# A change to a kernel

A Trainium2 kernel in raw Bass. Each change is traced through the code before it is run; then its result is given, and at the end why.

## The inputs

From the reference program:

~~~python
D_MODEL = 1024
BATCH = 1
SEQ = 512
DEPTH = 2
DEC_BATCH = 1
DEC_SEQ = 64
PAST_LEN = 512
CHUNK = 64
NORM_EPS = 1e-6
GLA_HEADS = 4
GLA_DV = D_MODEL // 2 // GLA_HEADS
GLA_DK = GLA_DV // 2
GLA_K = GLA_HEADS * GLA_DK
GLA_V = GLA_HEADS * GLA_DV
GLA_LR = 16
GLA_GATE_NORMALIZER = 16.0
RWKV_N = 64
RWKV_C = D_MODEL // 2
RWKV_HEADS = RWKV_C // RWKV_N
RWKV_W_LR = 64
RWKV_A_LR = 64
RWKV_G_LR = 128
RWKV_GN_EPS = 64e-5
GLA_COLS = 2 * GLA_K + 2 * GLA_V + GLA_LR
RWKV_COLS = 3 * RWKV_C + RWKV_W_LR + RWKV_A_LR + RWKV_G_LR
IN_COLS = GLA_COLS + RWKV_COLS
MIX_WIDTH = GLA_V + RWKV_C
D_FF = 2816
CONV_W = 3
kernel_name = 'hymba_gla_rwkv7_convffn_stream_step'
_drawn_inputs = setup_inputs
def setup_inputs(seed: int = 0) -> dict:
    key = jax.random.key(seed)
    ks = jax.random.split(key, 30)
    f32 = jnp.float32
    def nrm(k, shape, s):
        return jax.random.normal(k, shape, f32) * s
    return {
        'x_prompt': nrm(ks[0], (BATCH, SEQ, D_MODEL), 1.0),
        'x_sample': nrm(ks[1], (DEC_BATCH, DEC_SEQ, D_MODEL), 1.0),
        'state_gla': nrm(ks[2], (DEPTH, DEC_BATCH, GLA_HEADS, GLA_DK, GLA_DV), 0.1),
        'state_rwkv': nrm(ks[3], (DEPTH, DEC_BATCH, RWKV_HEADS, RWKV_N, RWKV_N), 0.1),
        'state_rwkv_shift': nrm(ks[4], (DEPTH, DEC_BATCH, RWKV_COLS), 1.0),
        'cache_ffn_conv': nrm(ks[5], (DEPTH, DEC_BATCH, CONV_W - 1, D_FF), 1.0),
        'norm_mix': 1.0 + nrm(ks[6], (DEPTH, D_MODEL), 0.02),
        'w_in': nrm(ks[7], (DEPTH, D_MODEL, IN_COLS), D_MODEL ** -0.5),
        'gla_gate_w2': nrm(ks[8], (DEPTH, GLA_LR, GLA_K), GLA_LR ** -0.5),
        'gla_gate_b': nrm(ks[9], (DEPTH, GLA_K), 0.1),
        'gla_norm_w': 1.0 + nrm(ks[10], (DEPTH, GLA_DV), 0.02),
        'rwkv_mu': jax.random.uniform(ks[11], (DEPTH, RWKV_COLS), f32),
        'rwkv_w0': nrm(ks[12], (DEPTH, RWKV_C), 0.5),
        'rwkv_w2': nrm(ks[13], (DEPTH, RWKV_W_LR, RWKV_C), 0.1),
        'rwkv_a0': nrm(ks[14], (DEPTH, RWKV_C), 0.1),
        'rwkv_a2': nrm(ks[15], (DEPTH, RWKV_A_LR, RWKV_C), 0.1),
        'rwkv_g2': nrm(ks[16], (DEPTH, RWKV_G_LR, RWKV_C), RWKV_G_LR ** -0.5),
        'rwkv_k_k': 0.85 + nrm(ks[17], (DEPTH, RWKV_C), 0.05),
        'rwkv_k_a': 1.0 + nrm(ks[18], (DEPTH, RWKV_C), 0.05),
        'rwkv_r_k': nrm(ks[19], (DEPTH, RWKV_HEADS, RWKV_N), 0.1),
        'rwkv_ln_w': 1.0 + nrm(ks[20], (DEPTH, RWKV_C), 0.02),
        'rwkv_ln_b': nrm(ks[21], (DEPTH, RWKV_C), 0.01),
        'w_out': nrm(ks[22], (DEPTH, MIX_WIDTH, D_MODEL), MIX_WIDTH ** -0.5),
        'norm_ffn': 1.0 + nrm(ks[23], (DEPTH, D_MODEL), 0.02),
        'ffn_w_up': nrm(ks[24], (DEPTH, D_MODEL, 2 * D_FF), D_MODEL ** -0.5),
        'ffn_conv_w': nrm(ks[25], (DEPTH, CONV_W, D_FF), CONV_W ** -0.5),
        'ffn_conv_b': nrm(ks[26], (DEPTH, D_FF), 0.01),
        'ffn_w_down': nrm(ks[27], (DEPTH, D_FF, D_MODEL), D_FF ** -0.5),
        'norm_final': 1.0 + nrm(ks[28], (D_MODEL,), 0.02),
    }
def setup_inputs(seed=0):
    import zlib
    import numpy as np
    out = dict(_drawn_inputs(seed))
    spreads = {}
    factors = {'gla_norm_w': 4.079,
     'rwkv_k_k': 14.052,
     'rwkv_ln_w': 5.299,
     'rwkv_ln_b': 21.455,
     'ffn_conv_b': 6.909,
     'norm_final': 7.498}
    for name, (base, spread) in spreads.items():
        noise = np.random.default_rng([zlib.crc32(name.encode()), seed]).standard_normal(out[name].shape)
        drawn = base * np.exp(spread * noise) if base else spread * noise
        out[name] = __import__('jax').numpy.asarray(drawn.astype(out[name].dtype))
    for name, factor in factors.items():
        out[name] = (out[name] * factor).astype(out[name].dtype)
    return out
~~~

## The kernel

This version passes the check below. Parts that the changes do not touch are left out, as marked.

~~~python
from contextlib import ExitStack
import concourse.bass as bass
from concourse import mybir
F32 = mybir.dt.float32
F32R = mybir.dt.float32r
BF16 = mybir.dt.bfloat16
ALU = mybir.AluOpType
ACT = mybir.ActivationFunctionType
P = 128
D = 1024
SEQ = 512
DEC = 64
DEPTH = 2
TOK = SEQ + DEC
C = 64
HT = TOK // 2
NCH = TOK // C
# ... lines 18 to 22 left out
NP = RC // P
GLA_COLS = 2 * GK + 2 * GV + 16
RWKV_COLS = 3 * RC + 256
RT = RWKV_COLS // P
# ... lines 27 to 66 left out
PRE_DV = ["zc", "zg", "lr", "kk0", "kk1", "cum0", "kk2", "cum1", "kk3", "cum2", "cum3", "nl0", "nm0", "nl1", "nm1", "mx0",
          "nl2", "nm2", "mx1", "ka0", "k0", "nl3", "nm3", "mx2", "ka1", "k1", "mx3", "ka2", "k2", "ka3", "k3", "z0", "az0", "z1", "az1",
          "nk0", "b0", "rk0", "bt0", "kt0", "at0", "rt0", "pl0", "nk1", "b1", "rk1", "bt1", "kt1",
          "at1", "rt1", "pl1", "nk2", "b2", "cg0", "cg1", "sc0", "sc1", "rk2", "bv0", "bt2", "kt2",
          "at2", "rt2", "pl2", "nk3", "bv1", "b3", "rk3", "bt3", "kt3", "at3", "rt3", "pl3",
          "qe0", "ke0", "el0", "bv2", "qe1", "ke1", "el1", "bv3"]
F_DV = ["pad", "l0", "l1", "c1", "c2", "h0", "h1", "hl"]
def turn(s, l, pair):
    return l * PAIRS_OF_LAYER + pair
PE_F = ["gram", "tok", "L1A", "L1B", "L2A", "L2B", "L3A", "L3B", "L4A", "L4B", "L5A", "L5B"]
AC_F = ["tok", "L1A", "L1B", "L2A", "L2B", "L3A", "L3B", "L4A", "L4B"]
DV_F = ["E", "D", "MA", "MB", "L2A", "L2B", "L3A", "L3B", "L4A", "L4B", "L5A", "L5B"]
PO_F = ["TA", "TB"]
PO_S = ["bv", "kv"]
PE_B = ["Zc", "Z", "Yc", "Z1", "Z2", "U", "S"]
AC_B = ["Zc", "Yc", "Z1", "U"]
DV_B = ["Z", "W", "Sa", "St"]
DV_A = ["Y"]
PE_G = ["scores", "tok", "out", "state"]
AC_G = ["tok", "oE", "oO"]
# ... lines 87 to 93 left out
O_AT = {0: 0, 2: 1, 4: 2, 6: 3, 7: 4}
Y_AT = {2: 0, 4: 1, 6: 2, 7: 3}
N_Y = len(Y_AT)
STATS = ["o0", "m0", "o1", "v0", "m1", "o2", "v1", "m2", "o3", "v2", "v3"]
LAST = NCH - 1
# ... lines 99 to 101 left out
def program(nc, x_prompt, x_sample, state_gla, state_rwkv, state_rwkv_shift, cache_ffn_conv,
# ... lines 103 to 106 left out
    with ExitStack() as ctx:
        def sb(name, shape, dt=F32, scope=ctx):
            return scope.enter_context(nc.sbuf_tensor(name, shape, dt))
        def sem(name):
            return ctx.enter_context(nc.semaphore(name))
# ... lines 112 to 154 left out
        staged = flat[:, 0:3 * NP * C].rearrange("p (a h t) -> p a h t", a=3, h=NP)
# ... lines 156 to 172 left out
        tok = [cut([P, 2, 3, 2, C]) for _ in range(2)]
        DET = [cut([P, 2, 2, 3, C]) for _ in range(2)]
# ... lines 175 to 205 left out
        RW = sb("RW", [P, RT + 2 * NP, TOK])
        R, KK, KA = RW[:, 0:RT], RW[:, RT:RT + NP], RW[:, RT + NP:RT + 2 * NP]
# ... lines 208 to 213 left out
        PS = [ctx.enter_context(nc.psum_tensor(f"ps{i}", [P, 1024], F32)) for i in range(4)]
        def bank(b):
            return PS[b // 2][:, 512 * (b % 2):512 * (b % 2) + 512]
        gr = [bank(0), bank(1)]
        tk = [bank(2), bank(3)]
# ... lines 219 to 229 left out
        def pair3(ap, n=C):
            return ap.rearrange("p (a b) -> p a b", b=n)
# ... lines 232 to 259 left out
        n_hi = sem("n_hi")
        n_lo = sem("n_lo")
        r_scaled, r_own, r_pad, r_out = sem("r_scaled"), sem("r_own"), sem("r_pad"), sem("r_out")
        silu_done = sem("silu_done")
        pre_pe = sem("pre_pe")
        pre_act = sem("pre_act")
        pre_dve = sem("pre_dve")
        st_pe = sem("st_pe")
        st_dve = sem("st_dve")
        pe_f, ac_f, dv_f, po_f = sem("pe_f"), sem("ac_f"), sem("dv_f"), sem("po_f")
        pe_b, ac_b, dv_b, dv_a = sem("pe_b"), sem("ac_b"), sem("dv_b"), sem("dv_a")
        pe_g, ac_g, dv_g = sem("pe_g"), sem("ac_g"), sem("dv_g")
        pe_y, ac_y, dv_c, dv_y, po_y = sem("pe_y"), sem("ac_y"), sem("dv_c"), sem("dv_y"), sem("po_y")
        pe_e, ac_e, dv_e, o_last = sem("pe_e"), sem("ac_e"), sem("dv_e"), sem("o_last")
        po_b = sem("po_b")
        po_s = sem("po_s")
        ac_r, dv_r = sem("ac_r"), sem("dv_r")
        pe_o, ac_o, dv_o, po_o = sem("pe_o"), sem("ac_o"), sem("dv_o"), sem("po_o")
        mo_hi, mo_lo, my_hi, my_lo = sem("mo_hi"), sem("mo_lo"), sem("my_hi"), sem("my_lo")
# ... lines 279 to 287 left out
        def pre(order, l, name):
            return l * len(order) + order.index(name) + 1
        def nth(order, n, name):
            return n * len(order) + order.index(name) + 1
# ... lines 292 to 299 left out
        def _(sp):
            def load(s, k, dst, src):
                sp.wait_ge(w_lo[s], k)
                sp.dma_start(dst, src).then_inc(w_loaded[s], 16)
# ... lines 304 to 306 left out
            def x_block(b):
                t0, w = BLOCKS[b]
                src = x_sample[0] if b == 0 else x_prompt[0, t0 - DEC:t0 - DEC + w, :]
                sp.dma_start(xin[0:w, b, :], src).then_inc(x_loaded[b], 16)
# ... lines 311 to 316 left out
            for l in range(0, DEPTH):
                def rows(name, src):
                    t, o, n = (rows_a, *ROWS_A[name]) if name in ROWS_A else (rows_b, *ROWS_B[name])
                    sp.dma_start(t[o:o + n, :], src).then_inc(rows_loaded, 16)
# ... lines 321 to 404 left out
        def _(po):
            e = nc.gpsimd
            n = 0
            def const(ins):
# ... lines 409 to 411 left out
                po.wait_ge(consts, n)
# ... lines 413 to 447 left out
            def split(s, k, width):
                po.wait_ge(w_hi[s], k + 1)
                e.tensor_tensor(wlo[s][:, 0:width], raw[s][:, 0:width], whi[s][:, 0:width].bitcast(F32),
                                ALU.subtract).then_inc(w_lo[s], 1)
            def spare_split(k):
                po.wait_ge(w_hi[0], k + 1)
# ... lines 454 to 457 left out
            po.wait_ge(w_lo[0], 1)
# ... lines 459 to 461 left out
            for l in range(0, DEPTH):
                def bonus_rest(p):
                    po.wait_ge(pre_act, pre(PRE_AC, l, f"bi{p}"))
# ... lines 465 to 467 left out
                for it in range(1 if l == 0 else 0, RT // 2):
                    for s in range(2):
                        split(s, turn(s, l, PAIRS["rwkv"] + it), KT * P)
                for it in range(0, GT // 2):
                    for s in range(2):
# ... lines 473 to 478 stand in the diff
                    n = l * NCH + j
                    for X, N in ((0, "A"), (1, "B")):
                        po.wait_ge(dv_f, nth(DV_F, n, "E"))
                        e.tensor_tensor(DET[1][:, X, :, 1, :], DET[0][:, X, :, 0, :],
                                        ident2[:, :].unsqueeze(1).broadcast_to([P, 2, C]), ALU.add).then_inc(po_f, 1)
                def group(g):
                    c0, w = GROUPS[g][0] * C, GROUPS[g][1] * C
                    return l * len(GROUPS) + g, slice(c0, c0 + w)
                def finish_o(g):
                    m, cc = group(g)
                    po.wait_ge(silu_done, (l + 1) * NP)
                    po.wait_ge(dv_o, l * len(GROUPS) + g + 1)
                    e.tensor_tensor(G[:, 4:8, cc], G[:, 4:8, cc], G[:, 8:12, cc], ALU.mult).then_inc(po_o, 1)
                def finish_y(g):
                    m, cc = l * N_Y + g, group(g)[1]
                    po.wait_ge(pre_act, pre(PRE_AC, l, "g3"))
                    po.wait_ge(dv_y, nth(DV_Y, m, "yn3"))
# ... lines 496 to 511 stand in the diff
                        stage(i + 2)
                    if i >= 1 and i % 2 == 1:
                        finish_o(i // 2)
                        if i >= 3:
                            finish_y(i // 2 - 1)
# ... lines 517 to 529 left out
        def _(pe):
# ... lines 531 to 555 left out
            def dense(s, k, hi, lo, kts, ready=None, first=0, step=1, spare=False):
                pe.wait_ge(w_lo[s], k + 1)
                pe.wait_ge(psum_free[s], k)
                for kt in range(kts):
                    if ready is not None:
                        pe.wait_ge(ready, first + step * (kt + 1))
# ... lines 562 to 590 left out
            for l in range(0, DEPTH):
# ... lines 592 to 601 left out
                def act(name):
                    pe.wait_ge(pre_act, pre(PRE_AC, l, name))
                def dve(name):
                    pe.wait_ge(pre_dve, pre(PRE_DV, l, name))
# ... lines 606 to 677 left out
                HEADS = (slice(0, C), slice(C, 2 * C))
                def all_four(X):
                    for hp in range(2):
                        for q in range(2):
                            yield hp, q, 2 * X + q, HEADS[hp], HEADS[q]
                def front(sem_, order, j, name):
                    pe.wait_ge(sem_, nth(order, l * NCH + j, name))
                back = glas = front
                def gram(j):
                    cc = bass.ds(j * C, C)
                    if j > 0:
                        front(dv_f, DV_F, j - 1, "L5B")
                    if j > 0 and j != 2:
                        back(ac_b, AC_B, j - 1, "Zc")
                    for X in range(2):
                        for b in range(2):
                            at = (2 * X + b) * P
                            for hp, q, p, own, tok_half in all_four(X):
                                src = R[own, 4 + p, cc] if b else KA[own, p, cc]
                                e.matmul(gr[hp][tok_half, at:at + P], src, RW[own, p:p + RT + 1:RT, cc], start=True, stop=True)
                        for hp, q, p, own, tok_half in all_four(X):
                            mm = e.matmul(tk[hp][tok_half, 384 + X * C:384 + (X + 1) * C], KK[own, p, cc], KA[own, p, cc],
                                          start=True, stop=True)
                    mm.then_inc(pe_f, 1)
                def tokens(j):
                    front(po_s, PO_S, j, "kv")
                    front(dv_f, DV_F, j, "D")
                    for a in range(3):
                        for X in range(2):
                            mm = e.transpose(tk[X][:, a * P:(a + 1) * P],
                                             staged[:, a, 2 * X:2 * X + 2, :].rearrange("p q t -> p (q t)"), ident[:, :])
# ... lines 709 to 735 stand in the diff
                        for X in range(2):
                            n = 2 * hp + X
                            yield n, hp, X, out[:, n * C:(n + 1) * C]
                def carried(i):
                    cc = bass.ds(i * C, C)
                    front(ac_f, AC_F, i, "L4B")
# ... lines 742 to 745 left out
                    for X in range(2):
                        for hp, q, p, own, tok_half in all_four(X):
                            mm = e.matmul(gr[hp][tok_half, X * C:(X + 1) * C], KK[own, p, cc], St[own, p, :],
                                          start=True, stop=True)
                    mm.then_inc(pe_b, 1)
                def carried_y(i):
                    cc = bass.ds(i * C, C)
                    glas(dv_g, DV_G, i, "Sa")
                    if i > 0:
                        back(dv_a, DV_A, i - 1, "Y")
                    for p in range(NP):
                        for h in HEADS:
                            mm = e.matmul(gb[h, p * C:(p + 1) * C], St[h, p, :], R[h, p, cc], start=True, stop=True)
                    mm.then_inc(pe_b, 1)
                def solve_z(i):
                    front(ac_f, AC_F, i, "tok")
                    front(dv_f, DV_F, i, "MB")
                    glas(ac_g, AC_G, i, "oE")
                    if i > 0:
                        back(dv_a, DV_A, i - 1, "Y")
                    for n, hp, X, o in solved(zb):
                        for h in HEADS:
                            mm = e.matmul(o[h], EK[i % 2][h, hp, X, 1, C:2 * C], tok[i % 2][h, X, 2, hp, :],
                                          start=True, stop=True)
                    mm.then_inc(pe_b, 2 if i == 1 else 1)
                def solve_z1(i):
                    back(dv_b, DV_B, i, "Z")
                    front(dv_f, DV_F, i, "L5B")
                    for n, hp, X, o in solved(zb[:, 256:512]):
                        for h in HEADS:
                            mm = e.matmul(o[h], Tf[i % 2][h, n, :], Z[h, n, :], start=True, stop=True)
                    mm.then_inc(pe_b, 2 if i == 1 else 1)
                def solve_z2(i):
                    back(ac_b, AC_B, i, "Z1")
                    for n, hp, X, o in solved(zb):
                        for h in HEADS:
                            mm = e.matmul(o[h], EK[i % 2][h, hp, X, 0, C:2 * C], Z1[h, n, :], start=True, stop=True)
                    mm.then_inc(pe_b, 1)
                def solve_u(i):
                    back(dv_b, DV_B, i, "W")
                    for n, hp, X, o in solved(zb[:, 256:512]):
                        for h in HEADS:
# ... lines 788 to 895 left out
                def chunk_mean(i, out, src):
                    return e.matmul(pair3(out), mean64[:, :], src, start=True, stop=True).then_inc(pe_e, 1)
# ... lines 898 to 902 left out
                for i in range(-1, LAST):
                    j = i + 1
                    po_, py = O_AT.get(i), Y_AT.get(i)
# ... lines 906 to 1003 left out
                for h in range(HALVES):
                    for it in range(0, FT):
                        for s in range(2):
                            first = h == 0 and it == 0 and s == 0
# ... lines 1008 to 1012 left out
                    for it in range(0, KT // 2):
                        for s in range(2):
                            first = it == 0 and s == 0
# ... lines 1016 to 1043 left out
        def _(ac):
# ... lines 1045 to 1067 left out
            def added(l, pair, c, width, after, rows=False, ready=False):
                for k in range(KT):
# ... lines 1070 to 1075 left out
                    if c is not None:
# ... lines 1077 to 1079 left out
                        else:
                            square(c, k)
                            e.activation(xg[:, k, :], x[:, k, :], ACT.Copy, scale=gain(c, k)).then_inc(n_t, 1)
# ... lines 1083 to 1086 left out
                    if rows and k == 2:
                        ac.wait_ge(rows_turned, l + 1)
                        ac.wait_ge(stored, l * 64)
                        e.activation(rowout[0:2 * RT, 0, :], PS[3][0:2 * RT, 0:P], ACT.Copy).then_inc(rows_copied, 1)
# ... lines 1091 to 1115 left out
            e.activation(nrs[:, :], PS[2][:, 0:TOK], ACT.Copy).then_inc(n_rs, 2)
            for l in range(0, DEPTH):
                def pe_(name):
                    ac.wait_ge(pre_pe, pre(PRE_PE, l, name))
                def dve(name):
                    ac.wait_ge(pre_dve, pre(PRE_DV, l, name))
                def mine(name):
                    ac.wait_ge(pre_act, pre(PRE_AC, l, name))
                def cells(ap):
                    return ap.rearrange("p (c t) -> p c t", t=CP)[:, :, 1:CP]
                def decays(p):
                    if p == 0:
                        dve("cum3")
                    e.activation(pair3(T[p][:, 0:TOK]), cells(cum[:, p, :]), ACT.Exp, scale=KAPPA).then_inc(pre_act, 1)
                    mine(f"pi{p}")
                    e.activation(cum[:, p, :], cum[:, p, :], ACT.Exp, scale=-KAPPA).then_inc(pre_act, 1)
                def round_rows(p, ready, name, free):
# ... lines 1133 to 1138 left out
                    for b, part in enumerate("hi"):
                        e.activation(rest_hi[b], G[:, 8 + p, b * HT:(b + 1) * HT], ACT.Copy).then_inc(pre_act, 1)
# ... lines 1141 to 1144 left out
                for t in range(0, RT):
# ... lines 1146 to 1153 left out
                    e.activation(T[2 + s][:, 0:TOK], T[s][:, 1:1 + TOK], ACT.Copy, scale=one_mu[:, j:j + 1]).then_inc(r_own, 1)
                    e.activation(last_rows[:, :, j:j + 1], T[s][:, 64:TOK + 1:SEQ].unsqueeze(2), ACT.Copy).then_inc(r_own, 1)
# ... lines 1156 to 1161 left out
                    if 3 <= t < 7:
# ... lines 1163 to 1169 left out
                        e.activation(KA[:, p, :], PS[3][:, 0:TOK], ACT.Sigmoid, bias=pcol("a0", p)).then_inc(pre_act, 1)
# ... lines 1171 to 1188 left out
                def copy_gate(p):
                    dve(f"pl{p}")
                    pe_(f"g{p}")
                    e.activation(gate[:, p, :], PS[3][:, 0:TOK], ACT.Copy).then_inc(pre_act, 1)
# ... lines 1193 to 1195 left out
                for t in range(0, GT):
# ... lines 1197 to 1212 left out
                    if t in (4, 5):
                        q = t - 4
                        dve(f"sc{q}")
                        e.activation(pair3(Ei[:, q, :]), cells(cg[:, q, :]), ACT.Exp, scale=-1.0 / 16).then_inc(pre_act, 1)
# ... lines 1217 to 1226 left out
                    if t == 10:
                        bonus_bias(2)
                bonus_bias(3)
                copy_gate(3)
                def step(sem_, order, j, name):
                    ac.wait_ge(sem_, nth(order, l * NCH + j, name))
                def copy_tokens(j):
                    step(pe_f, PE_F, j, "tok")
                    e.activation(tok[j % 2].rearrange("p x a h t -> p x (a h t)"),
# ... lines 1236 to 1246 stand in the diff
                        e.activation(Zc.rearrange("p (h x) t -> p h (x t)", h=2),
                                     PS[0].rearrange("p (h n) -> p h n", h=2)[:, :, 0:2 * C], ACT.Copy).then_inc(ac_b, 1)
                def copy_carried_y(i):
                    if i != 1:
                        step(pe_b, PE_B, i, "Yc")
                        e.activation(Yc[:, :, :], pair3(gb[:, 0:4 * C]), ACT.Copy).then_inc(ac_b, 1)
                def copy_back(i, name, dst, src):
                    step(pe_b, PE_B, i, name)
                    e.activation(dst, pair3(src), ACT.Copy).then_inc(ac_b, 3 if i == 1 and name == "Z1" else 1)
                def group(g):
                    c0, w = GROUPS[g][0] * C, GROUPS[g][1] * C
                    return l * len(GROUPS) + g, slice(c0, c0 + w), w
                def square_o(g):
# ... lines 1260 to 1262 left out
                    for q in ("oE", "oO"):
                        ac.wait_ge(ac_g, nth(AC_G, l * NCH + sum(GROUPS[g]) - 1, q))
# ... lines 1265 to 1282 left out
                def round_stat(name):
# ... lines 1284 to 1289 left out
                    if kind == "m":
                        ac.wait_ge(dv_a, nth(DV_A, l * NCH + sum(GROUPS[g]) - 1, "Y"))
# ... lines 1292 to 1295 left out
                    for b in range(2):
                        src = R[:, 2 * b:2 * b + 2, cc] if kind == "m" else \
                            pair3(SQ[:, int(kind == "o"), b * 2 * w:(b + 1) * 2 * w], w)
                        e.activation(pair3(rest_hi[b][:, 0:2 * w], w), src, ACT.Copy).then_inc(ac_r, 1)
# ... lines 1300 to 1315 left out
                def mixed_o(g):
# ... lines 1317 to 1321 left out
                    e.activation(mh[:, 0:4, cc], G[:, 4:8, cc], ACT.Copy).then_inc(mo_hi, 1)
                def mixed_y(g):
# ... lines 1324 to 1328 left out
                    e.activation(mh[:, 4:8, cc], R[:, 0:4, cc], ACT.Copy).then_inc(my_hi, 1)
                def square_chunk(name, src, dst):
                    ac.wait_ge(dv_e, nth(DV_E, l, "c" + name))
                    e.activation(dst, src, ACT.Square).then_inc(ac_e, 1)
                def log_chunk(name, src, dst):
                    ac.wait_ge(pe_e, nth(PE_E, l, "v" + name))
                    e.activation(dst, pair3(src), ACT.Ln, bias=scal[:, 2:3]).then_inc(ac_e, 1)
                for i in range(-1, LAST):
                    j = i + 1
                    po_, py = O_AT.get(i), Y_AT.get(i)
                    if i >= 0:
                        copy_carried(i)
                        copy_carried_y(i)
                        if po_ is not None and j < LAST:
                            square_o(po_)
                        copy_back(i, "Z1", Z1[:, :, :], zb[:, 256:512])
                        if po_ is not None and j < LAST:
                            round_stat(f"o{po_}")
                    if i >= 1 and i % 2 == 1:
                        rstd_o(i // 2)
                        if i >= 3:
                            rstd_y(i // 2 - 1)
                    if i >= 2 and i % 2 == 0:
                        mixed_o(i // 2 - 1)
                        if i >= 4:
                            mixed_y(i // 2 - 2)
                    copy_tokens(j)
                    copy_powers(j, 0, 1)
                    copy_powers(j, 1, 1)
                    if i >= 0:
                        copy_back(i, "U", U[:, :, :], zb[:, 256:512])
                    if i + 1 in Y_AT and i + 1 < LAST - 1:
                        round_stat(f"m{Y_AT[i + 1]}")
                    if py is not None and i < LAST - 1:
                        square_y(py)
                    if po_ is not None and i < LAST - 1:
                        log_o(po_)
                    copy_powers(j, 0, 2)
                    copy_powers(j, 1, 2)
                    if i == LAST - 1:
                        square_y(py)
                    if py is not None:
                        round_stat(f"v{py}")
                    step(pe_g, PE_G, j, "tok")
                    e.activation(gtok[:, :], gb[:, 0:6 * C], ACT.Copy).then_inc(ac_g, 1)
                    copy_powers(j, 0, 3)
                    copy_powers(j, 1, 3)
                    if i == LAST - 1:
                        mixed_o(i // 2)
                        mixed_y(i // 2 - 1)
                    elif py is not None:
                        log_y(py)
                    step(pe_g, PE_G, j, "out")
                    for hp in range(2):
                        e.activation(G[:, 4 + hp:7 + hp:2, bass.ds(j * C, C)], pair3((zb, gb)[hp][:, 0:2 * C]), ACT.Copy)\
                         .then_inc(ac_g, 1)
# ... lines 1385 to 1388 left out
                    if i == LAST - 1:
                        log_y(py)
                seventh, eighth = slice((LAST - 1) * C, LAST * C), slice(LAST * C, TOK)
# ... lines 1392 to 1412 left out
                def widen_tile(h, it, next_width):
                    t = (l * HALVES + h) * FT + it
                    f = h * FT + it
                    first = h == 0 and it == 0
# ... lines 1417 to 1427 left out
                    e.activation(HH(it), hf[:, :], ACT.Copy).then_inc(f_hi, 1)
# ... lines 1429 to 1449 left out
        def _(dv):
# ... lines 1451 to 1474 left out
            for l in range(0, DEPTH):
# ... lines 1476 to 1482 left out
                def pe_(name):
                    dv.wait_ge(pre_pe, pre(PRE_PE, l, name))
                def act(name):
                    dv.wait_ge(pre_act, pre(PRE_AC, l, name))
                def mine(name):
                    dv.wait_ge(pre_dve, pre(PRE_DV, l, name))
                e.memset(cum[:, :, :].rearrange("p a (c t) -> p a c t", t=CP)[:, :, :, 0], 0.0).then_inc(pre_dve, 1)
                e.memset(cg[:, :, :].rearrange("p a (c t) -> p a c t", t=CP)[:, :, :, 0], 0.0).then_inc(pre_dve, 1)
# ... lines 1491 to 1496 left out
                def low_rank():
                    pe_("lr")
                    e.tensor_tensor(by_half(G[:, 7, :]), acc(PS[2]), by_half(nrs[:, :]), ALU.mult).then_inc(pre_dve, 1)
# ... lines 1500 to 1519 left out
                def key(p):
                    row_of(4 + p)
                    e.tensor_scalar(KK[:, p, :], R[:, 4 + p, :], pcol("k_k", p), None, ALU.mult).then_inc(pre_dve, 1)
                def decay_sum(p):
                    act(f"w{p}")
                    mine("zc")
                    e.tensor_tensor_scan(cum[:, p, :], restart[:, :], cum[:, p, :], 0.0, ALU.mult, ALU.add)\
                     .then_inc(pre_dve, 1)
                def key_norm(p):
                    pe_(f"n{p}")
                    e.tensor_scalar(by_half(G[:, 8 + p, :]), acc(PS[2 + p % 2]), 1e-24 / 64, None, ALU.max)\
                     .then_inc(pre_dve, 1)
                def key_rest(p):
                    act(f"ni{p}")
                    for b in range(2):
                        e.tensor_tensor(rest_lo[b], G[:, 8 + p, b * HT:(b + 1) * HT], rest_hi[b].bitcast(F32),
                                        ALU.subtract).then_inc(pre_dve, 1)
# ... lines 1537 to 1543 left out
                def nk(p):
                    act(f"kn{p}")
                    e.scalar_tensor_tensor(out=KK[:, p, :], in0=KK[:, p, :], scalar=1.0, in1=G[:, 8 + p, :],
                                           op0=ALU.mult, op1=ALU.mult).then_inc(pre_dve, 1)
                def b_vector(p):
                    mine(f"nk{p}")
                    e.scalar_tensor_tensor(out=KA[:, p, :], in0=KK[:, p, :], scalar=1.0, in1=KA[:, p, :],
                                           op0=ALU.mult, op1=ALU.mult).then_inc(pre_dve, 1)
                def rk(p):
                    row_of(p)
                    mine(f"b{p}")
                    e.scalar_tensor_tensor(out=G[:, 8 + p, :], in0=R[:, p, :], scalar=r_k64[:, p:p + 1], in1=R[:, 4 + p, :],
                                           op0=ALU.mult, op1=ALU.mult).then_inc(pre_dve, 1)
                def b_tilde(p):
                    act(f"pi{p}")
                    mine(f"b{p}")
                    e.scalar_tensor_tensor(out=KA[:, p, :], in0=KA[:, p, :], scalar=1.0, in1=T[p][:, 0:TOK],
                                           op0=ALU.mult, op1=ALU.mult).then_inc(pre_dve, 1)
                def k_tilde(p):
                    mine(f"rk{p}")
                    e.scalar_tensor_tensor(out=R[:, 4 + p, :], in0=R[:, 4 + p, :], scalar=1.0, in1=T[p][:, 0:TOK],
                                           op0=ALU.mult, op1=ALU.mult).then_inc(pre_dve, 1)
                def a_tilde(p):
                    act(f"pp{p}")
                    v = cum[:, p, :].rearrange("p (c t) -> p c t", t=CP)
                    e.scalar_tensor_tensor(out=pair3(KK[:, p, :]), in0=pair3(KK[:, p, :]), scalar=-1.0,
                                           in1=v[:, :, 0:C], op0=ALU.mult, op1=ALU.mult).then_inc(pre_dve, 1)
                def r_tilde(p):
                    e.scalar_tensor_tensor(out=pair3(R[:, p, :]), in0=pair3(R[:, p, :]), scalar=1.0, in1=cells(cum[:, p, :]),
                                           op0=ALU.mult, op1=ALU.mult).then_inc(pre_dve, 1)
                def last_decays(p):
                    e.tensor_copy(Plast[:, p, :], cum[:, p, C::CP]).then_inc(pre_dve, 1)
                def logits(q):
                    z, az = G[:, 4 + 2 * q, :], G[:, 5 + 2 * q, :]
                    pe_(f"l{q}")
                    e.tensor_scalar(z, PS[2 + q][:, 0:TOK], pcol("gate_b", q), None, ALU.add).then_inc(pre_dve, 1)
                    mine(f"z{q}")
                    e.scalar_tensor_tensor(out=az, in0=z, scalar=-1.0, in1=z, op0=ALU.mult, op1=ALU.max)\
                     .then_inc(pre_dve, 1)
                def gate_sums():
                    for q in range(2):
                        act(f"lz{q}")
                        e.scalar_tensor_tensor(out=cells(cg[:, q, :]), in0=pair3(G[:, 4 + 2 * q, :]), scalar=0.0,
                                               in1=pair3(G[:, 5 + 2 * q, :]), op0=ALU.min, op1=ALU.subtract)\
                         .then_inc(pre_dve, 1)
                    for q in range(2):
                        mine(f"cg{q}")
                        e.tensor_tensor_scan(cg[:, q, :], restart[:, :], cg[:, q, :], 0.0, ALU.mult, ALU.add)\
                         .then_inc(pre_dve, 1)
                def bonus(p):
                    pe_(f"b{p}")
                    mine(f"kt{p}")
                    e.tensor_tensor(by_half(T[p][:, 0:TOK]), acc(PS[2]), by_half(R[:, 8 + p, :]), ALU.mult)\
                     .then_inc(pre_dve, 1)
                def gla_scaled(q):
# ... lines 1599 to 1601 left out
                    e.scalar_tensor_tensor(out=pair3(G[:, q, :]), in0=pair3(G[:, q, :]), scalar=0.125, in1=cells(cg[:, q, :]),
                                           op0=ALU.mult, op1=ALU.mult).then_inc(pre_dve, 1)
                    e.scalar_tensor_tensor(out=G[:, 2 + q, :], in0=G[:, 2 + q, :], scalar=1.0, in1=Ei[:, q, :],
                                           op0=ALU.mult, op1=ALU.mult).then_inc(pre_dve, 1)
                    e.tensor_copy(EgL[:, q, :], cg[:, q, C::CP]).then_inc(pre_dve, 1)
# ... lines 1607 to 1686 left out
                def step(sem_, order, j, name):
                    dv.wait_ge(sem_, nth(order, l * NCH + j, name))
                def mask_inverse(j):
                    step(pe_f, PE_F, j, "gram")
                    det = DET[0].rearrange("p h x c t -> p (h x) c t")
                    e.tensor_tensor(det[:, :, 0, :], PS[0].rearrange("p (a b t) -> p a b t", a=4, b=2)[:, :, 0, C:2 * C],
                                    m_be[:, :].unsqueeze(1).broadcast_to([P, NP, C]), ALU.mult).then_inc(dv_f, 1)
                    e.tensor_tensor(DET[0][:, :, :, 2, :],
                                    PS[1].rearrange("p (h n) -> p h n", h=2)[:, :, 6 * C:8 * C]
                                    .rearrange("p h (x t) -> p h x t", x=2),
                                    m_bd[:, :].unsqueeze(1).unsqueeze(1).broadcast_to([P, 2, 2, C]), ALU.mult).then_inc(dv_f, 1)
                def mask_gram(j, hp):
                    e.tensor_tensor(EK[j % 2][:, hp].rearrange("p x b t -> p x (b t)"), gr[hp].rearrange("p (x n) -> p x n", x=2),
                                    m_gram[:, :, :].rearrange("p b t -> p (b t)").unsqueeze(1).broadcast_to([P, 2, 2 * P]),
                                    ALU.mult).then_inc(dv_f, 1)
                def add_power(j, X, k):
                    N = "AB"[X]
                    step(pe_f, PE_F, j, f"L{k}{N}")
                    if k == 2:
# ... lines 1706 to 1712 stand in the diff
                    step(pe_b, PE_B, i, "Z")
                    if i == 1:
                        e.tensor_copy(Z[:, :, :], pair3(zb[:, 0:256])).then_inc(dv_b, 1)
                    else:
                        step(ac_b, AC_B, i, "Zc")
                        e.tensor_tensor(Z[:, :, :], Zc[:, :, :], pair3(zb[:, 0:256]), ALU.add).then_inc(dv_b, 1)
                def add_y(i):
                    y = by_pair(R[:, 0:4, bass.ds(i * C, C)])
                    step(pe_b, PE_B, i, "S")
                    if i == 1:
                        e.tensor_copy(y, from_rows(0)).then_inc(dv_a, 1)
                    else:
                        step(ac_b, AC_B, i, "Yc")
                        e.tensor_tensor(y, by_pair(Yc), from_rows(0), ALU.add).then_inc(dv_a, 1)
                def add_rest(i):
                    step(pe_b, PE_B, i, "Z2")
                    step(dv_b, DV_B, i, "Z")
                    e.tensor_tensor(W[:, :, :], Z[:, :, :], pair3(zb[:, 0:256]), ALU.add).then_inc(dv_b, 1)
                def new_state(i):
                    decay = Plast[:, :, i:i + 1].broadcast_to([P, NP, C])
                    step(pe_b, PE_B, i, "S")
# ... lines 1734 to 1747 left out
                def new_gla_state(j):
                    step(pe_g, PE_G, j, "state")
                    decay = EgL[:, :, j:j + 1].broadcast_to([P, 2, GDV])
                    if j == 1:
                        e.tensor_tensor(Sg[:, :, :], pair3(gb[:, 0:256], GDV), decay, ALU.mult).then_inc(dv_g, 2)
                    else:
                        if j > 0:
                            step(dv_g, DV_G, j - 1, "Sg")
                        e.tensor_tensor(Sg[:, :, :], Sg[:, :, :], pair3(gb[:, 0:256], GDV), ALU.add).then_inc(dv_g, 1)
# ... lines 1757 to 1769 left out
                def stat_rest(name):
# ... lines 1771 to 1773 left out
                    for b in range(2):
                        src = R[:, 2 * b:2 * b + 2, cc] if kind == "m" else \
# ... lines 1776 to 1778 left out
                def scale_o(g):
                    m, cc, w = group(g)
                    dv.wait_ge(ac_o, nth(AC_O, m, "oex"))
                    e.scalar_tensor_tensor(out=G[:, 4:8, cc], in0=G[:, 4:8, cc], scalar=pcol("gla_w"),
                                           in1=pair3(SQ[:, 1, 0:NP * w], w), op0=ALU.mult, op1=ALU.mult).then_inc(dv_o, 1)
# ... lines 1784 to 1798 left out
                def keep_states(c, src):
                    dv.wait_ge(st_pe, l * 3 + c)
                    e.tensor_copy(StT, pair3(src[:, 0:NP * C])).then_inc(kept, 1)
# ... lines 1802 to 1807 left out
                for i in range(-1, LAST):
                    j = i + 1
                    po_, py = O_AT.get(i), Y_AT.get(i)
# ... lines 1811 to 1848 left out
                    if i == -1:
                        dv.wait_ge(st_pe, l * 3 + 1)
                        e.tensor_copy(St[:, :, :], pair3(pb[:, 0:NP * C])).then_inc(st_dve, 1)
# ... lines 1852 to 1978 left out
~~~

## The check

Each version is built for the chip and then run in the instruction-level simulator with its race detector on. The run must end, and the outputs must be finite and agree with the reference within bounds. A version can fail by a data race, a semaphore race, a deadlock, NaN or inf, wrong values, a read of memory that it has not written, or a refusal by the build. The simulator fills memory that was never written with NaN and refuses most reads of bytes that still belong to an earlier tile.

## Change 1, to the kernel above

~~~diff
--- before.py
+++ after.py
@@ -473,6 +473,16 @@
                         split(s, turn(s, l, PAIRS["gla"] + it), KT * P)
                         if 2 * it + s in (3, 5, 8, 11):
                             bonus_rest((3, 5, 8, 11).index(2 * it + s))
+                def stage(j):
+                    cc = slice(j * C, (j + 1) * C)
+                    if j == 0:
+                        for name in ("kt3", "bt3", "ke1"):
+                            po.wait_ge(pre_dve, pre(PRE_DV, l, name))
+                    else:
+                        po.wait_ge(pe_f, nth(PE_F, l * NCH + j - 1, "tok"))
+                    e.tensor_copy(staged[:, 0], KA[:, :, cc]).then_inc(po_s, 1)
+                    e.tensor_copy(staged[:, 1:3].rearrange("p a h t -> p (a h) t"), R[:, 4:12, cc]).then_inc(po_s, 1)
+                stage(0)
                 for s in range(2):
                     split(s, turn(s, l, PAIRS["out"]), KT * P)
                 def start_inverse(j):
@@ -496,16 +506,6 @@
                     e.tensor_tensor(R[:, 0:4, cc], R[:, 0:4, cc], BV[:, :, cc], ALU.add).then_inc(po_y, 1)
                     po.wait_ge(po_y, nth(PO_Y, l * (N_Y - 1) + g, "yb"))
                     e.tensor_tensor(R[:, 0:4, cc], R[:, 0:4, cc], gate[:, :, cc], ALU.mult).then_inc(po_y, 1)
-                def stage(j):
-                    cc = slice(j * C, (j + 1) * C)
-                    if j == 0:
-                        for name in ("kt3", "bt3", "ke1"):
-                            po.wait_ge(pre_dve, pre(PRE_DV, l, name))
-                    else:
-                        po.wait_ge(pe_f, nth(PE_F, l * NCH + j - 1, "tok"))
-                    e.tensor_copy(staged[:, 0], KA[:, :, cc]).then_inc(po_s, 1)
-                    e.tensor_copy(staged[:, 1:3].rearrange("p a h t -> p (a h) t"), R[:, 4:12, cc]).then_inc(po_s, 1)
-                stage(0)
                 for i in range(-1, LAST):
                     start_inverse(i + 1)
                     if i < LAST - 1:
@@ -709,27 +709,22 @@
                     mm.then_inc(pe_f, 1)
                 def level(j, hp, k):
                     N, d = "AB"[hp], DET[(k + 1) % 2]
-                    powers = gr[hp][:, 0:4 * C].rearrange("p (x c t) -> p x c t", x=2, c=2)
-                    product = pair3(tk[hp][:, 0:2 * C])
+                    out = gr[hp][:, 0:6 * C].rearrange("p (x c t) -> p x c t", x=2, c=3)
                     if k == 1:
                         front(dv_f, DV_F, j, "M" + N)
                     else:
                         front(ac_f, AC_F, j, f"L{k - 1}{N}")
                         if k == 2:
                             front(po_f, PO_F, j, "T" + N)
-                            front(ac_f, AC_F, j, "tok")
                         else:
                             front(dv_f, DV_F, j, f"L{k - 1}{N}")
                     for X in range(2):
                         for h in HEADS:
-                            if k < 4:
-                                mm = e.matmul(powers[h, X, 0], d[h, hp, X, 2], d[h, hp, X, 0], start=True, stop=True)
+                            if k < 5:
+                                mm = e.matmul(out[h, X, 2], d[h, hp, X, 0], d[h, hp, X, 2], start=True, stop=True)
                         for h in HEADS:
-                            if k < 5:
-                                mm = e.matmul(powers[h, X, 1], d[h, hp, X, 0], d[h, hp, X, 2], start=True, stop=True)
-                        for h in HEADS:
-                            if k > 1:
-                                mm = e.matmul(product[h, X], d[h, hp, X, 2], d[h, hp, X, 1], start=True, stop=True)
+                            a, z = {1: (0, 1), 2: (0, 2), 3: (0, 2), 4: (1, 2), 5: (1, 2)}[k]
+                            mm = e.matmul(out[h, X, a:z], d[h, hp, X, 2], d[h, hp, X, a:z], start=True, stop=True)
                     mm.then_inc(pe_f, 1)
                 def solved(out):
                     for hp in range(2):
@@ -1236,11 +1231,11 @@
                                  PS[1].rearrange("p (x n) -> p x n", x=2)[:, :, 0:6 * C], ACT.Copy).then_inc(ac_f, 1)
                 def copy_powers(j, hp, k):
                     step(pe_f, PE_F, j, f"L{k}" + "AB"[hp])
-                    src = gr[hp][:, 0:4 * C].rearrange("p (x c t) -> p x c t", x=2, c=2)
+                    src = gr[hp][:, 0:6 * C].rearrange("p (x c t) -> p x c t", x=2, c=3)
                     if k < 4:
-                        e.activation(DET[k % 2][:, hp, :, 0:3:2, :], src, ACT.Copy).then_inc(ac_f, 1)
-                    else:
-                        e.activation(DET[k % 2][:, hp, :, 2, :], src[:, :, 1, :], ACT.Copy).then_inc(ac_f, 1)
+                        e.activation(DET[k % 2][:, hp, :, 0:3:2, :], src[:, :, 0:3:2, :], ACT.Copy).then_inc(ac_f, 1)
+                    else:
+                        e.activation(DET[k % 2][:, hp, :, 2, :], src[:, :, 2, :], ACT.Copy).then_inc(ac_f, 1)
                 def copy_carried(i):
                     if i != 1:
                         step(pe_b, PE_B, i, "Zc")
@@ -1706,7 +1701,7 @@
                         step(po_f, PO_F, j, "T" + N)
                     else:
                         step(dv_f, DV_F, j, f"L{k - 1}{N}")
-                    src = pair3(tk[X][:, 0:2 * C])
+                    src = gr[X][:, 0:6 * C].rearrange("p (x c t) -> p x c t", x=2, c=3)[:, :, 1, :]
                     dst = DET[k % 2][:, X, :, 1, :] if k < 5 else Tf[j % 2][:, 2 * X:2 * X + 2, :]
                     e.tensor_tensor(dst, DET[(k + 1) % 2][:, X, :, 1, :], src, ALU.add).then_inc(dv_f, 1)
                 def add_z(i):
~~~

### Trace

1. Hunks in diff order.
 - GpSimd: `stage` and `stage(0)` move ahead of the two `split` calls for `out`. This touches `staged` (a view of `flat`), `KA`, `R[:, 4:12]` and `po_s`.
 - GpSimd: the old definition and call are removed; the later `stage(i + 2)` calls stay.
 - PE `level`: `product` in `tk[hp]` (banks 2, 3) disappears. All results go to `gr[hp][:, 0:6 * C]` (banks 0, 1) in three slots, slots 0 and 1 by one matmul. The `ac_f` "tok" wait goes.
 - ACT `copy_powers`: reads slots 0 and 2 of the new layout.
 - DVE `add_power`: reads slot 1 of `gr[X]` instead of `tk[X]`.

2. Does the moved `stage(0)` read finished data? It keeps its waits for "kt3", "bt3" and "ke1". "bt3" finishes `KA[:, 3]` and "kt3" finishes `R[:, 7]`; `pre_dve` is a counted list, and "ke1" is later than both. Rows `R[:, 8:12]` are read by `bonus`, not written there. The two `split` calls now wait behind DVE's "ke1". Nothing printed before "ke1" consumes the `out` weights, so no cycle shows. `flat`'s other uses are left out, so an aliasing fault there cannot be decided.

3. Is the removed "tok" wait needed? At k = 2, `front(ac_f, AC_F, j, "L1A")` remains, and `AC_F` lists "tok" ahead of "L1A". ACT issues `copy_tokens(j)` first. The Trainium skill gives ACT a strict FIFO queue. The products no longer overwrite `tk` either, so the removal costs nothing.

4. Operands and arithmetic. `DET` is `[P, 2, 2, 3, C]`.
 - k = 1 reads `DET[0]`, slot 0 by slot 2, giving slots 0 and 2.
 - k = 2 reads `DET[1]`, slots 0:2; slot 1 comes from GpSimd's `start_inverse`, covered by the `po_f` "TA"/"TB" wait.
 - k = 3 reads `DET[0]`; slot 1 comes from DVE's L2, covered by the `dv_f` wait.
 - k = 4 makes slots 1 and 2, and k = 5 makes slot 1 only.
 
 Each moving operand has at most 128 columns, and the output is 384 of 512 fp32 columns, inside one bank. `start=True` overwrites every output, so bits cleared elsewhere in the bank lose no partial sum. The algebra matches the removed products.

5. Does PE overwrite a level before both readers are done? L2A waits `ac_f` "L1A", and L1 has no DVE reader. L3A waits `ac_f` "L2A" and `dv_f` "L2A". L4 and L5 repeat this. Within the level chain, write after read is closed.

6. Do the two readers of one level collide? Take j = 0, hp = 0, k = 2. `mm.then_inc(pe_f, 1)` brings `pe_f` to 4 ("gram", "tok", "L1A", "L1B" precede, so "L2A" is 5; the first figure is corrected to 5). ACT runs `step(pe_f, PE_F, j, f"L{k}" + "AB"[hp])`, then reads `gr[0]` slots 0 and 2. DVE runs `step(pe_f, PE_F, j, f"L{k}{N}")`, then `step(po_f, PO_F, j, "T" + N)`, and reads `gr[0]` slot 1. `po_f` "TA" depends only on `dv_f` "E", long past. Neither engine waits for the other's read.

 Both reads cover all 128 partitions of bank 0 and are released by the same increment. Columns 64:128 and 256:320 against the others do not separate them: the Trainium skill's PSUM page says two engines in one bank and quadrant collide whatever the columns, reads against reads included, with wrong data returned. Earlier, ACT read bank 0 and DVE bank 2, so they were separate.

7. Does something else order them at k = 3 or k = 4? At k = 3 DVE adds `dv_f` "L2A", its own semaphore. At k = 4 ACT reads slot 2 and DVE slot 1 on the same release, and DVE adds only `dv_f` "L3A". ACT's program order may delay it behind other work, but that is timing, not a wait. For j = 4 the text is identical, and for j = 8 it is too. The B half is the same in bank 1.

8. What follows L5 in the same bank? `carried(i)` begins with `front(ac_f, AC_F, i, "L4B")` and writes `gr[hp][tok_half, X * C:(X + 1) * C]`, columns 0:128. L5's slot 1 for X = 0 now lies in columns 64:128 of that bank. ACT has no L5 copy, so "L4B" does not show that DVE has read L5. The printed wait does not cover the new reader.

 Lines 742 to 745 are left out, and so is the DVE order of L5 against the state update. A state wait there could cover L5B indirectly; this remains a suspicion. The visible `dv_f` "L5B" waits in `gram(j)` and `solve_z1` come for other work. `gram(i + 1)` also waits for "Zc", the copy of `carried(i)`'s result, so `carried(i)` precedes it and is not protected by it.

9. Does `gram(j)` itself stay safe? It waits `dv_f` "L5B" of j - 1 before writing `gr`, so the new slot-1 read of the last level has finished by then. L1A writes after "MA", whose DVE read of `gr[0]` is done; "MB" reads the other bank.

10. Weighing. Staging, operands, semaphore counts and algebra hold on the printed lines. The concurrent ACT and DVE reads of banks 0 and 1 at levels 2 to 4 have no ordering edge; the overwrite by `carried` of unread L5 columns is a second likely hazard of the same class. The level 2 collision is met first, in the first chunk. The forecast is a data race in PSUM, with the remaining doubt being whether read-against-read sharing is flagged and what the unseen lines of `carried` wait on.

Verdict before the run: it fails with a data race (chance of passing: 17 in 100).

### Result

The version failed with a data race.

~~~text
PsumBankConflict: PSUM bank conflict (core 0): DVE READ(ps0) and the earlier Activation READ(ps0) both use PSUM bank 0, partitions 0-31, and nothing orders them: the earlier instruction is Activation instruction #145 and engine DVE is only synchronized with Activation instructions through #143.
Prior Instruction I-16619 : ACT Activation wait:S[pe_f]>=5 out=[dt.float32@work_set+3584:[[9216, 128], [192, 2], [128, 2], [1, 64]]] in=[dt.float32@ps0_set:[[1024, 128], [192, 2], [128, 2], [1, 64]], 0, 1, 0] func=ActivationFunctionType.Copy  update:S[ac_f]++1
Current Instruction I-19008 : DVE TensorTensor wait:S[po_f]>=1 out=[dt.float32@work_set+3648:[[9216, 128], [192, 2], [1, 64]]] in=[dt.float32@work_set+4416:[[9216, 128], [192, 2], [1, 64]], dt.float32@ps0_set+64:[[1024, 128], [192, 2], [1, 64]]] op=AluOpType.add  update:S[dv_f]++1
~~~

## Trying a fix

Step 6 found it: ACT #145 (`pe_f` >= 5, "L2A") and DVE (`po_f` >= 1) both read `ps0`, bank 0. ACT must wait for DVE at levels 2 to 4. Step 8 stands: L5 returns to `tk`, since on the printed lines `carried` waits only for "L4B", which then covers DVE's L4 reads.

~~~diff
--- before.py
+++ after.py
@@ -710,4 +710,5 @@
                 def level(j, hp, k):
                     N, d = "AB"[hp], DET[(k + 1) % 2]
+                    last = pair3(tk[hp][:, 0:2 * C])
                     out = gr[hp][:, 0:6 * C].rearrange("p (x c t) -> p x c t", x=2, c=3)
                     if k == 1:
@@ -725,5 +726,6 @@
                         for h in HEADS:
                             a, z = {1: (0, 1), 2: (0, 2), 3: (0, 2), 4: (1, 2), 5: (1, 2)}[k]
-                            mm = e.matmul(out[h, X, a:z], d[h, hp, X, 2], d[h, hp, X, a:z], start=True, stop=True)
+                            mm = e.matmul(out[h, X, a:z] if k < 5 else last[h, X:X + 1], d[h, hp, X, 2], d[h, hp, X, a:z],
+                                          start=True, stop=True)
                     mm.then_inc(pe_f, 1)
                 def solved(out):
@@ -1232,4 +1234,6 @@
                 def copy_powers(j, hp, k):
                     step(pe_f, PE_F, j, f"L{k}" + "AB"[hp])
+                    if k > 1:
+                        step(dv_f, DV_F, j, f"L{k}" + "AB"[hp])
                     src = gr[hp][:, 0:6 * C].rearrange("p (x c t) -> p x c t", x=2, c=3)
                     if k < 4:
@@ -1702,5 +1706,6 @@
                     else:
                         step(dv_f, DV_F, j, f"L{k - 1}{N}")
-                    src = gr[X][:, 0:6 * C].rearrange("p (x c t) -> p x c t", x=2, c=3)[:, :, 1, :]
+                    src = gr[X][:, 0:6 * C].rearrange("p (x c t) -> p x c t", x=2, c=3)[:, :, 1, :] if k < 5 else \
+                        pair3(tk[X][:, 0:2 * C])
                     dst = DET[k % 2][:, X, :, 1, :] if k < 5 else Tf[j % 2][:, 2 * X:2 * X + 2, :]
                     e.tensor_tensor(dst, DET[(k + 1) % 2][:, X, :, 1, :], src, ALU.add).then_inc(dv_f, 1)
~~~

ACT's copy of each level from 2 to 4 now follows DVE's read, so every `ac_f` wait for such a copy, including that of `carried`, also covers that read. L5 keeps its earlier bank and its `gram` guard. No count changes. The main risk is a deadlock if DVE's left-out order puts work that needs a later ACT step ahead of L2, L3 or L4. A hidden alias of `staged` is a smaller one. Chance of passing: 77 in 100.

The patched version passed the check.

The run confirms the added edge: ACT's copies of levels 2 to 4 follow DVE's reads, and the feared deadlock did not appear; the patched version was not run on a chip. The patch cures the fault. It gives up the overlap of the two reads and level 5's place in `gr`. "`carried` waits only for "L4B"" is a guess, since lines 742 to 745 are left out; no run tested that hunk alone.

## Why change 1 failed

The rule comes from the message and the Trainium skill's PSUM page: two engines in one bank and quadrant collide, reads against reads and disjoint columns included. In the kernel before the change, `add_power` had DVE read `tk[X]`, another bank than the one ACT copied from. A chip would be harmed whenever the reads overlap: the page measures collision errors and wrong data for this pairing.

The trace in hindsight. Step 6 decided it, with the right bank, level and missing edge; its count of 5 and its columns 64:128 and 256:320 recount correctly. Step 8 has one false step: "`gram(i + 1)` also waits for "Zc"" fails at i = 1, where `if j > 0 and j != 2` skips the wait.

The result settles the doubt whether read against read is flagged. Step 8's second hazard, `carried` over unread level-5 columns, was reported by no run and rested on left-out lines. The patched version does not have it, because level 5 writes `tk[hp]`, not the bank `carried` writes. Step 2 left the aliasing of `flat` undecided, since its lines are left out; the patched version keeps the moved `stage(0)` and passed. Step 7 rightly set ACT's possible delay aside as timing, not a wait.

To carry over. When a change packs results that two engines access into the same bank and quadrant of PSUM, check that waits order the two accesses, even when both are reads: one shared producer increment does not order its two consumers, and disjoint columns do not separate them.
